# A change to a kernel

A Trainium2 kernel in Tile. Each change is traced through the code before it is run; then its result is given, and at the end why.

## The inputs

From the reference program:

~~~python
D_MODEL = 1024
BATCH = 1
SEQ = 512
DEPTH = 2
GRID_W = 64
CTX_LEN = 256
HEAD_DIM = 64
N_HEADS_A = 8
N_KV_A = 2
N_HEADS_B = 8
N_KV_B = 2
BRANCH_WIDTH = 512
CONV_K = 3
WINDOW = 128
Q_BLOCK = 128
N_BRANCH = 3
N_EXPERTS = 16
EXPERT_HIDDEN = 1024
CAPACITY_FACTOR = 2
ROPE_BASE = 10000.0
EPS = 1e-6
NEG_INF = -1e30
KV_A = N_KV_A * HEAD_DIM
KV_B = N_KV_B * HEAD_DIM
KV_END = 2 * KV_A + 2 * KV_B
OFF_QA = KV_END
OFF_QB = OFF_QA + N_HEADS_A * HEAD_DIM
OFF_CONV = OFF_QB + N_HEADS_B * HEAD_DIM
OFF_GATE = OFF_CONV + 3 * BRANCH_WIDTH
PROJ_WIDTH = OFF_GATE + N_BRANCH * D_MODEL
DEPTH_2 = 1
A_HEAD_DIM = 64
A_HEADS_PER_GROUP = 4
A_GROUPS = ((128, 1), (512, 4), (2048, 16))
A_HEADS = A_HEADS_PER_GROUP * len(A_GROUPS)
A_WIDTH = A_HEADS * A_HEAD_DIM
A_OUT = A_HEADS_PER_GROUP * A_HEAD_DIM
A_ROT_DIM = A_HEAD_DIM // 4
A_ROPE_THETA = 500000.0
B_HEADS = 8
B_NOPE = 64
B_ROPE = 32
B_QK = B_NOPE + B_ROPE
B_V = 64
B_Q_RANK = 512
B_KV_RANK = 256
B_ROPE_THETA = 10000.0
def setup_inputs(seed=0):
    out = dict(first_inputs(seed))
    for name, value in second_inputs(seed + 1).items():
        if name != "x":
            out[name + "_2"] = value
    return out
def setup_inputs(seed=0):
    import zlib
    import numpy as np
    out = dict(_drawn_inputs(seed))
    spreads = {}
    factors = {'g_mix': 3.532,
     'g_ffn': 4.627,
     'qg_a': 8.0,
     'kg_a': 8.0,
     'qg_b': 8.0,
     'kg_b': 8.0,
     'sink_b': 8.0,
     'b_gate_2': 64.0,
     'mla_q_norm_2': 22.68,
     'norm_mix_pre_2': 6.072,
     'mla_kv_norm_2': 8.0,
     'w_o_a_2': 3.127,
     'norm_mix_post_2': 8.0,
     'norm_mlp_pre_2': 8.0,
     'norm_mlp_post_2': 21.702}
    for name, (base, spread) in spreads.items():
        noise = np.random.default_rng([zlib.crc32(name.encode()), seed]).standard_normal(out[name].shape)
        drawn = base * np.exp(spread * noise) if base else spread * noise
        out[name] = __import__('jax').numpy.asarray(drawn.astype(out[name].dtype))
    for name, factor in factors.items():
        out[name] = (out[name] * factor).astype(out[name].dtype)
    return out
~~~

## The kernel

This version passes the check below. Parts that the changes do not touch are left out, as marked.

~~~python
from contextlib import ExitStack
import numpy as np
import concourse.bass as bass
import concourse.tile as tile
from concourse import mybir
F32 = mybir.dt.float32
F32R = mybir.dt.float32r
BF16 = mybir.dt.bfloat16
U32 = mybir.dt.uint32
AF = mybir.ActivationFunctionType
ALU = mybir.AluOpType
AX = mybir.AxisListType.X
PSUM = bass.MemoryType.PSUM
DRAM = bass.MemoryType.DRAM
D = 1024
KD = 8
TL = 512
TC = 256
NE = 16
EPS = 1e-6
MASKED = -(2.0 ** 100)
def shape_constants():
# ... lines 23 to 51 left out
    lat = (r // 64) == (e % 2)
# ... lines 53 to 56 left out
class Kernel:
    def __init__(self, tc, ins, out, dbg=None, stop=None):
        self.tc, self.nc, self.A, self.out = tc, tc.nc, ins, out
        self.dbg = dbg or {}
        self.background, self.later = [], []
        self.ticks, self.period, self.r, self.rp = 0, 1, {}, None
        self.route, self.aff = {}, {}
        self.dbufs = None
        self.stop = stop
    def dump(self, name, ap):
        if name in self.dbg:
            if ap.dtype == F32R:
                ap = ap.bitcast(F32)
            self.nc.sync.dma_start(self.dbg[name], ap)
    def mm3(self, ps, wh, wl, xh, xl, first, last):
        mm = self.nc.tensor.matmul
        mm(ps, wh, xh, start=first, stop=False)
        mm(ps, wh, xl, start=False, stop=False)
        mm(ps, wl, xh, start=False, stop=last)
    def weights(self, parts, n=1024):
# ... lines 77 to 79 left out
        raw = wp.tile([128, 1024], F32, name="raw", tag="raw", bufs=nraw)
        for dst, src in parts:
            nc.sync.dma_start(dst(raw), src)
        h = wp.tile([128, 1024], F32R, name="wh", tag="wh", bufs=nw)
# ... lines 84 to 97 left out
    def fm(self, W, nk, c0, ncol, xh, xl, T, consume, heads=False):
        for g in range(0, ncol, 256):
            gw = min(256, ncol - g)
            nj = gw // 128
            ps = [self.pd.tile([128, 512], F32, name="d", tag="d", bufs=self.dbufs) for _ in range(nj)]
            for ch in range(0, nk, 4):
                ck = min(4, nk - ch)
                if heads:
                    h, l = self.load_w_heads(W, c0 + g, gw)
                else:
                    h, l = self.load_w(W, ch, ck, c0 + g, gw)
                for jj in range(nj):
                    js = slice(jj * 128, jj * 128 + 128)
                    for k in range(ck):
                        self.mm3(ps[jj][:, :T], h[:, k, js], l[:, k, js], xh[:, ch + k, :], xl[:, ch + k, :],
                                 ch + k == 0, ch + k == nk - 1)
                    if ch + ck == nk:
                        consume(g // 128 + jj, ps[jj][:, :T])
                yield
    def accumulators(self, n):
        ps = [self.pd.tile([128, 512], F32, name="d", tag="d", bufs=self.dbufs) for _ in range(min(n, self.nd))]
        return ps + [self.po.tile([128, 512], F32, name="o", tag="o") for _ in range(n - len(ps))]
    def tm(self, W, nk, c0, ncol, xh, xl, T, consume, load=None):
        nt = T // 128
        per = 1024 // ncol
        load = load or self.load_w
        chunks = [(ch, min(per, nk - ch)) for ch in range(0, nk, per)]
        def product(t, ps, ch, ck, h, l):
            ts = slice(t * 128, t * 128 + 128)
            for k in range(ck):
                self.mm3(ps[:, :ncol], xh[:, ch + k, ts], xl[:, ch + k, ts], h[:, k, :], l[:, k, :],
                         ch + k == 0, ch + k == nk - 1)
        if len(chunks) <= 2:
            ws = [load(W, ch, ck, c0, ncol) for ch, ck in chunks]
            for t in range(nt):
                ps = self.pd.tile([128, 512], F32, name="d", tag="d", bufs=self.dbufs)
                for (ch, ck), (h, l) in zip(chunks, ws):
                    product(t, ps, ch, ck, h, l)
                self.flush(3)
                self.later.append([3, consume(t, ps[:, :ncol])])
                if t % 2:
                    yield
            return
        ps = self.accumulators(nt)
        for ch, ck in chunks:
            h, l = load(W, ch, ck, c0, ncol)
            for t in range(nt):
                product(t, ps[t], ch, ck, h, l)
            if ch + ck < nk:
                yield
        self.flush()
        for t in range(nt):
            self.later.append([2, consume(t, ps[t][:, :ncol])])
        yield
    def flush(self, keep=0):
# ... lines 153 to 164 left out
    def do(self, *gens):
        for g in gens:
            for _ in g:
                self.tick()
    def weave(self, dense, att, ratio):
        def step(gen, other):
            try:
                c = next(gen)
            except StopIteration:
                return False
            if gen is dense:
                self.tick()
            while c is not None and not c():
                assert step(other, gen)
            return True
        due, live = 0.0, True
        while step(dense, att):
            due += ratio
            while live and due >= 1:
                due -= 1
                live = step(att, dense)
        while step(att, dense):
            pass
    def rstd(self, r, s, n):
        nc = self.nc
        m = s.shape[1]
        nc.vector.tensor_scalar(r, s, 1.0 / n, EPS, ALU.mult, ALU.add)
        nc.gpsimd.tensor_tensor(r, r, self.mhalf[:, :m], ALU.pow)
    def spread(self, r, T):
        nc = self.nc
        ps = self.pd.tile([128, 512], F32, name="rps", tag="d", bufs=self.dbufs)
        for t in range(T // 128):
            dg = self.sp.tile([128, 128], F32, name="diag", tag="diag", bufs=2)
            nc.vector.tensor_scalar(dg, self.ident, r[:, t:t + 1], None, ALU.mult)
            nc.tensor.matmul(ps[:, t * 128:t * 128 + 128], self.ones, dg, start=True, stop=True)
        rb = (self.rp or self.tp).tile([128, T], F32, name="nr", tag="rstd" if self.rp is None else f"rstd{T}", bufs=1)
        nc.scalar.activation(rb, ps[:, :T], AF.Copy)
        return rb
    def norm(self, x, nk, T, n):
        nc = self.nc
        acc = None
        for k in range(nk):
            sq = self.tp.tile([128, T], F32, name="nsq", tag="tmp", bufs=5)
            nc.scalar.activation(sq, x[:, k, :], AF.Square)
            if acc is None:
                acc = sq
            else:
                nc.vector.tensor_add(acc, acc, sq)
        nt = T // 128
        ps = self.pd.tile([128, 512], F32, name="nps", tag="d", bufs=self.dbufs)
        for t in range(nt):
            nc.tensor.matmul(ps[:, t:t + 1], acc[:, t * 128:t * 128 + 128], self.ones[:, 0:1], start=True, stop=True)
        r = self.sp.tile([128, 4], F32, name="nrc", tag="nrc", bufs=2)
        self.rstd(r[:, :nt], ps[:, :nt], n)
        return self.spread(r, T)
    def split(self, h, l, x):
        self.nc.scalar.activation(h, x, AF.Copy)
        self.nc.vector.tensor_sub(l, x, h)
    def norm_split(self, x, nk, T, A, B, h, l, r=None):
        nc = self.nc
        if r is None:
            r = self.norm(x, nk, T, nk * 128)
        for k in range(nk):
            t = self.tp.tile([128, T], F32, name="xn", tag="tmp", bufs=5)
            nc.vector.scalar_tensor_tensor(t, x[:, k, :], A[:, k:k + 1], r, ALU.mult, ALU.mult)
            if B is None:
                self.split(h[:, k, :], l[:, k, :], t)
            else:
                nc.scalar.activation(h[:, k, :], t, AF.Identity, bias=B[:, k:k + 1])
                nc.vector.scalar_tensor_tensor(l[:, k, :], t, B[:, k:k + 1], h[:, k, :].bitcast(F32), ALU.add,
                                               ALU.subtract)
    def gained(self, x, A, h, l):
        nc = self.nc
        for k in range(x.shape[1]):
            nc.scalar.activation(h[:, k, :], x[:, k, :], AF.Copy, scale=A[:, k:k + 1])
            nc.vector.scalar_tensor_tensor(l[:, k, :], x[:, k, :], A[:, k:k + 1], h[:, k, :].bitcast(F32), ALU.mult,
                                           ALU.subtract)
    def column_rstd(self, x, r):
        nc = self.nc
        T = x.shape[2]
        acc = None
        for k in range(x.shape[1]):
            sq = self.tp.tile([128, T], F32, name="nsq", tag="tmp", bufs=5)
            nc.scalar.activation(sq, x[:, k, :], AF.Square)
            if acc is None:
                acc = sq
            else:
                nc.vector.tensor_add(acc, acc, sq)
        ps = self.pd.tile([128, 512], F32, name="nps", tag="d", bufs=self.dbufs)
# ... lines 254 to 259 stand in the diff
            self.nc.tensor.matmul(ps[:, i:i + 1], a, self.ones[:, 0:1], start=True, stop=True)
    def rows_to_cols(self, rows, n, name):
        nc = self.nc
        ps = self.pd.tile([128, 512], F32, name="cps", tag="d", bufs=self.dbufs)
        nc.tensor.transpose(ps[:, :n], rows[:n, :], self.ident[:n, :n])
        c = self.cp.tile([128, n], F32, name=name, tag=name)
        nc.vector.tensor_copy(c, ps[:, :n])
        return c
    def constants(self):
        nc, A, cp = self.nc, self.A, self.cp
        self.ident = cp.tile([128, 128], F32, name="ident")
        nc.sync.dma_start(self.ident, A["k_ident"])
        self.identr = cp.tile([128, 128], F32R, name="identr")
        nc.vector.tensor_copy(self.identr, self.ident)
        self.identb = cp.tile([128, 128], BF16, name="identb")
        nc.vector.tensor_copy(self.identb, self.ident)
        self.ones = cp.tile([128, 128], F32, name="ones")
        nc.vector.memset(self.ones, 1.0)
        self.mhalf = cp.tile([128, 8], F32, name="mhalf")
        nc.vector.memset(self.mhalf, -0.5)
        self.mask = self.load_masks(cp, 0, 2)
    def load_masks(self, pool, lo, hi):
        nc = self.nc
        m = pool.tile([128, hi - lo, 128], BF16, name="mask")
        for i in range(lo, hi):
            f = self.sp.tile([128, 128], F32, name="mf", tag="diag", bufs=2)
            nc.gpsimd.dma_start(f, self.A["k_mask"][:, i, :])
            nc.vector.tensor_copy(m[:, i - lo, :], f)
        return m
    def load_layer_vectors(self, l):
        nc, A = self.nc, self.A
        rows = self.tp.tile([128, 512], F32, name="rows", tag="hn", bufs=4)[:, :128]
        def ld(r0, ap, n):
            nc.scalar.dma_start(rows[r0:r0 + n, :], ap)
        v = lambda ap: ap.rearrange("(r p) -> r p", p=128)
        ld(0, v(A["b_ada"][l]), 48)
        ld(48, v(A["g_mix"][l]), 8)
        ld(56, v(A["g_ffn"][l]), 8)
        ld(64, A["conv_w"][l].rearrange("j (r p) -> (j r) p", p=128), 12)
        n = 76
        if l == 0:
            ld(76, v(A["c"][0]), 8)
            ld(84, v(A["c_ctx"]), 8)
            n = 92
        return self.rows_to_cols(rows, n, f"vec{l}")
    def silu_cond(self, vec):
        nc = self.nc
        cs = self.cp.tile([128, 8, 2], F32, name="cs")
        for i in range(2):
            nc.scalar.activation(cs[:, :, i], vec[:, 76 + 8 * i:84 + 8 * i], AF.Silu)
        cst = self.cp.tile([128, 8, 4], F32R, name="cst")
        nc.scalar.activation(cst[:, :, 0:2], cs, AF.Copy)
# ... lines 312 to 323 left out
    def drain(self):
        while self.background:
            self.step()
    def ada(self, l, pieces):
        nc = self.nc
        W = self.A["w_ada"][l]
        vec, mod = self.vec[l], self.mod[l]
        for p in pieces:
            s = self.tp.tile([128, 32], F32, name="asum", tag="asum", bufs=2)
            for q in range(4):
                ps = self.pd.tile([128, 512], F32, name="d", tag="d", bufs=self.dbufs)[:4, :256]
                for ch in range(0, 8, 4):
                    h, lo = self.load_w(W, ch, 4, p * 1024 + q * 256, 256)
# ... lines 337 to 360 left out
    def load_transposed(self, src, T, dst):
# ... lines 362 to 365 left out
        for t in range(nt):
            xts.append(self.xt.tile([128, 1024], F32, name="xtok"))
# ... lines 368 to 404 left out
    def head_norm(self, xv, H, gain, t):
        nc, tp = self.nc, self.tp
        W = H * 64
        view = lambda a: a[:, :W].rearrange("p (h d) -> p h d", d=64)
        sq = view(tp.tile([128, 512], F32, name="hsq", tag="hn", bufs=4))
# ... lines 410 to 413 left out
        n = view(tp.tile([128, 512], F32, name="hn", tag="hn", bufs=4))
# ... lines 415 to 425 left out
    def kv_consume(self, gain, kT, V):
        nc = self.nc
        def consume(t, ps):
            raw = self.tp.tile([128, 512], F32, name="kvraw", tag="hn", bufs=4)[:, :256]
# ... lines 430 to 452 left out
    def q_consume(self, gain, qT):
        nc = self.nc
        def consume(t, ps):
            raw = self.tp.tile([128, 512], F32, name="qraw", tag="hn", bufs=4)[:, :256]
# ... lines 457 to 476 left out
        p = self.pp.tile([128, s1 - s0], F32, name="prob", tag="prob", bufs=4)
# ... lines 478 to 486 left out
        pt = self.pt.tile([128, 512], F32, name="ppt", tag="t")
# ... lines 488 to 504 left out
    def attend(self, i, g, qT, kT, V, ckT, cV, lat, sink, oh, ol):
        nc = self.nc
        window = sink is not None
        tiles = [] if not lat else ([t for t in (i - 1, i, i + 1) if 0 <= t < 4] if window else list(range(4)))
        nl = len(tiles) * 128
        s0 = 512 - nl
        qs = slice(i * 128, i * 128 + 128)
        probs = []
        for h in range(4):
            S = self.ps.tile([128, 1024], F32, name="S", tag="S")
# ... lines 515 to 535 left out
    def conv(self, l, xh, xl, T, oh, ol):
        nc = self.nc
        W = self.A["w_in"][l]
        off = 1536
        cw = self.vec[l][:, 64:76]
        for hf in range(2):
            keep = {}
# ... lines 543 to 563 left out
    def branch(self, l, b, xh, xl, T, o, md, g0=0, g1=1024):
# ... lines 565 to 599 left out
    def mixer(self, l, lat, xh, xl, x_dram, md, gd, kvc, sink, xpool, h2d, row0, xL=None):
# ... lines 601 to 604 left out
        W = self.A["w_in"][l]
        kv = {}
# ... lines 607 to 612 left out
            kT = [self.ap.tile([128, 2, T], F32R, name="kT", tag="kT", bufs=3) for _ in range(2)]
            V = [self.ap.tile([128, nt, 128], F32R, name="V", tag="V", bufs=3) for _ in range(2)]
# ... lines 615 to 633 left out
        done = set()
# ... lines 635 to 662 left out
        mh = self.hx.tile([128, 8, T], F32R, name="mh", tag="xh")
        ml = self.hx.tile([128, 8, T], F32R, name="ml", tag="xl")
        self.do(self.last_branch(l, 1, T, ob, gd, md, mh, ml))
        xn = xpool.tile([128, 8, T], F32, name="xn", tag="x")
        if lat:
            self.drain()
# ... lines 669 to 672 left out
            xo = self.tp.tile([128, T], F32, name="xo", tag="tmp", bufs=5)
# ... lines 674 to 679 left out
    def ffn_input(self, l, lat, T, x, h2d, row0):
# ... lines 681 to 683 left out
        A, B = self.mcol(l, i, 4), self.mcol(l, i, 3)
# ... lines 685 to 691 left out
        for hf in range(2):
# ... lines 693 to 701 left out
        acc = self.tp.tile([128, 512], F32, name="acc", tag="oj", bufs=1)[:, :T]
        lg = self.po.tile([128, 512], F32, name="o", tag="o")[:, :nt * NE].rearrange("p (t e) -> p t e", e=NE)
        def put(j):
            sq = acc if j == 0 else self.tp.tile([128, 512], F32, name="sq", tag="tmp", bufs=5)[:, :T]
# ... lines 706 to 713 left out
            ps = self.ps.tile([128, 1024], F32, name="S", tag="S")
# ... lines 715 to 731 left out
                    ps = self.pt.tile([128, 512], F32, name="hpt", tag="t")
# ... lines 733 to 735 left out
                    tok = self.tp.tile([128, 512], F32, name="tok", tag="big", bufs=4)
# ... lines 737 to 748 left out
        pt = self.pd.tile([128, 512], F32, name="apt", tag="d", bufs=self.dbufs)
# ... lines 750 to 768 left out
        pt = self.pd.tile([128, 512], F32, name="rpt", tag="d", bufs=self.dbufs)
# ... lines 770 to 776 left out
        nc, cp = self.nc, self.cp
        rm = cp.tile([128, 2, NE], F32, name="rm", tag="rm")
        nc.sync.dma_start(rm, self.A["k_rows"])
        t = cp.tile([128, 2, NE], F32, name="slot", tag="slot")
# ... lines 781 to 794 left out
    def experts(self, l, xL, xCd, h2d):
        nc, A = self.nc, self.A
        both = l == 0
        with ExitStack() as es:
            P = lambda n, b, **k: self.pool(es, n, b, **k)
# ... lines 800 to 850 left out
                        yl[nm, hl] = yp.tile([128, 1024], F32R, name=nm + "hl"[hl], tag=nm[:2] + "hl"[hl], bufs=bufs)
# ... lines 852 to 916 left out
            self.drain()
            if both:
                nc.sync.dma_start(xCd, xC)
    def pool(self, es, n, b=1, **k):
        if k.get("space") is not DRAM:
            k["reuse_waits"] = "tile"
        return es.enter_context(self.tc.tile_pool(name=n, bufs=b, **k))
# ... lines 924 to 926 left out
        self.tp, self.sp = self.pool(es, "tmp", 2), self.pool(es, "small", 4)
        self.pd, self.ps = self.pool(es, "pd", d, space=PSUM), self.pool(es, "ps", 1, space=PSUM)
        self.pt, self.po = self.pool(es, "pt", t, space=PSUM), self.pool(es, "po", 1, space=PSUM)
    def attention_pools(self, es, **k):
        self.ap, self.pp, self.hp = self.pool(es, "at", **k), self.pool(es, "pp", 2, **k), self.pool(es, "hp", 2, **k)
    def first_block(self):
        nc, A = self.nc, self.A
        dp = self.dp
# ... lines 935 to 942 left out
        self.vec, self.mod = {}, {}
# ... lines 944 to 946 left out
        for l in range(2):
            first = l == 0
            with ExitStack() as es:
# ... lines 950 to 952 left out
                with ExitStack() as e1:
# ... lines 954 to 970 left out
                    lh = self.hx.tile([128, 8, TL], F32R, name="hh", tag="xh")
                    ll = self.hx.tile([128, 8, TL], F32R, name="hl", tag="xl")
                    with ExitStack() as e2:
                        if first:
# ... lines 975 to 985 left out
                            hx = self.pool(e2, "hx0")
                            hh, hl = (hx.tile([128, 8, TC], F32R, name="hC" + c) for c in "hl")
                        else:
                            xc0 = self.op.tile([128, 8, TC], F32, name="xC", tag="o")
                            nc.sync.dma_start(xc0, xCd)
                            hh, hl = (self.ap.tile([128, 8, TC], F32R, name="hC" + c, tag="qT", bufs=2) for c in "hl")
# ... lines 992 to 1012 left out
                if first:
                    with ExitStack() as e1:
# ... lines 1015 to 1018 left out
                        hh = self.hx.tile([128, 8, TC], F32R, name="hh", tag="xh")
                        hl = self.hx.tile([128, 8, TC], F32R, name="hl", tag="xl")
# ... lines 1021 to 1025 left out
                        self.drain()
# ... lines 1027 to 1057 left out
    def turn_heads(self, src, dst, n):
        nc = self.nc
        for lo in range(0, n, 4):
            hi = min(n, lo + 4)
            w = src(lo).shape[1]
            pt = self.pt.tile([128, 512], F32, name="tpt", tag="t")
            for i in range(lo, hi):
                c = (i - lo) * 128
                nc.tensor.transpose(pt.bitcast(F32R)[:w, c:c + 128], src(i), self.identr)
            p = pt[:w, :(hi - lo) * 128].rearrange("p (i f) -> p i f", f=128)
            if lo == 0:
                nc.scalar.activation(dst(lo, hi), p, AF.Copy)
            else:
                nc.vector.tensor_copy(dst(lo, hi), p)
    def dilated_heads(self, jp, hh, hl, pool, r, r8, parts):
        nc = self.nc
        W = self.A["w_in_2"]
        if "k" in parts:
            self.heads2 = (pool.tile([128, 6, TL], F32R, name="qT2", tag="qT2"),
                           pool.tile([128, 6, 2, TL], F32R, name="kT2", tag="kT2"),
                           pool.tile([128, 4, 3, 4, 64], F32R, name="V2", tag="V2"))
        qT, kT, V = self.heads2
        def rotated(t, ps, scale):
            raw = self.tp.tile([128, 512], F32, name="draw", tag="hn", bufs=4)[:, :384]
# ... lines 1082 to 1092 left out
        def k(t, ps):
            v = rotated(t, ps, r)
            for c in range(0, 6, 2):
# ... lines 1096 to 1100 left out
                dst = kT[:, c:c + 2, :, t * 128:t * 128 + 128].rearrange("p h x f -> p (h x) f")
                self.turn_heads(lambda i: hl_[:, i].rearrange("p a d -> p (a d)"), lambda lo, hi: dst, 4)
        def val(t, ps):
            raw = self.tp.tile([128, 512], F32, name="vraw", tag="hn", bufs=4)[:, :384]
# ... lines 1105 to 1108 left out
        for nm in parts:
# ... lines 1110 to 1112 left out
            if nm == "v":
                ps.append(self.pt.tile([128, 512], F32, name="vps", tag="t"))
            else:
                ps.append(self.ps.tile([128, 1024], F32, name="S", tag="S"))
# ... lines 1117 to 1128 left out
        pt = self.pt.tile([128, 512], F32, name="ppt", tag="t")
# ... lines 1130 to 1140 left out
    def join_head(self, o, par, oh, ol, turned=False):
        nc = self.nc
        m, c = slice(64 * par, 64 * par + 64), slice(64 - 64 * par, 128 - 64 * par)
        f = self.tp.tile([128, 512], F32, name="oj", tag="oj", bufs=1)
        nc.scalar.activation(f[m], o[c], AF.Copy)
        nc.vector.tensor_add(f[m], f[m], o[m])
        f, oh, ol = f[m], oh[m], ol[m]
        if turned:
            f = f.rearrange("p (c j) -> p c j", c=4)
            oh, ol = (a.rearrange("p (j c) -> p c j", c=4) for a in (oh, ol))
        nc.scalar.activation(oh, f, AF.Copy)
        nc.vector.tensor_sub(ol, f, oh)
    def dilated_attend(self, par, qT, kT, V, oh, ol, ready):
        nc = self.nc
        probs = []
        for c in range(4):
            cs = slice(c * 128, c * 128 + 128)
            S = self.ps.tile([128, 1024], F32, name="S", tag="S")
# ... lines 1159 to 1164 left out
            probs.append(self.softmax_head(S, 0, 768, None))
            yield
        yield ready
        o = self.po.tile([128, 512], F32, name="o", tag="o")
        for n in range(6):
            g, k0 = (0, n * 128) if n < 4 else (n - 3, 512 + (n - 4) * 128)
            blocks = [p[:, k0:k0 + 128] for p in probs]
            vs = [V[:, n if g == 0 else c, g, par * 2:par * 2 + 2].rearrange("p a d -> p (a d)") for c in range(4)]
# ... lines 1173 to 1175 left out
        self.join_head(o, par, oh, ol, True)
        yield
    def gate2(self, a, hh, hl, rb, gd):
        nc = self.nc
        def put(j, ps):
            g = self.tp.tile([128, TL], F32, name="g2", tag="tmp", bufs=5)
            nc.vector.tensor_mul(g, ps, rb)
            nc.scalar.activation(g, g, AF.Tanh, scale=0.5, bias=self.hb[:, a * 8 + j:a * 8 + j + 1])
            nc.sync.dma_start(gd[a][:, j, :], g)
        return self.fm(self.A["w_in_2"], 8, 3104 + a * 1024, 1024, hh, hl, TL, put)
    def mla_latents(self, hh, hl, r, vec, kpe, rq, rk, ld):
        nc, W = self.nc, self.A["w_in_2"]
        for c0, n, off, rr in ((2304, 4, 24, rq), (2816, 2, 28, rk)):
            acc = self.tp.tile([128, TL], F32, name="lacc", tag="lacc", bufs=1)
            def put(j, ps):
                sq = self.tp.tile([128, TL], F32, name="lsq", tag="tmp", bufs=5) if j else acc
                nc.scalar.activation(sq, ps, AF.Square)
                if j:
                    nc.vector.tensor_add(acc, acc, sq)
                h, l = (self.tp.tile([128, TL], F32R, name="lt", tag="tmp", bufs=5) for _ in range(2))
                g = vec[:, off + j:off + j + 1]
                nc.scalar.activation(h, ps, AF.Copy, scale=g)
                nc.vector.scalar_tensor_tensor(l, ps, g, h.bitcast(F32), ALU.mult, ALU.subtract)
                nc.sync.dma_start(ld[0][:, off - 24 + j, :], h.bitcast(F32))
                nc.sync.dma_start(ld[1][:, off - 24 + j, :], l.bitcast(F32))
            yield from self.fm(W, 8, c0, n * 128, hh, hl, TL, put)
            ps = self.pd.tile([128, 512], F32, name="lps", tag="d", bufs=self.dbufs)
            for t in range(4):
                nc.tensor.matmul(ps[:, t:t + 1], acc[:, t * 128:t * 128 + 128], self.ones[:, 0:1], start=True, stop=True)
            nc.vector.tensor_mul(rr, ps[:, :4], r)
            nc.vector.tensor_mul(rr, rr, r)
            self.rstd(rr, rr, n * 128)
            nc.vector.tensor_mul(rr, rr, r)
            yield
        ps = self.pd.tile([128, 512], F32, name="d", tag="d", bufs=self.dbufs)
        h, l = self.load_w(W, 0, 8, 3072, 32)
        for k in range(8):
            self.mm3(ps[:32, :], h[:, k], l[:, k], hh[:, k, :], hl[:, k, :], k == 0, k == 7)
        kr = self.tp.tile([128, 512], F32, name="kr", tag="tmp", bufs=5)
        nc.scalar.activation(kr[:32], ps[:32, :], AF.Copy)
        pt = self.pd.tile([128, 512], F32, name="kpt", tag="d", bufs=self.dbufs)
        for t in range(4):
            nc.tensor.transpose(pt[:, t * 32:t * 32 + 32], kr[:32, t * 128:t * 128 + 128], self.ident[:32, :32])
        nc.vector.tensor_mul(kpe, pt[:, :128].rearrange("p (t d) -> p t d", d=32), r[:, :, None].to_broadcast([128, 4, 32]))
# ... lines 1220 to 1257 stand in the diff
        probs = []
# ... lines 1259 to 1265 stand in the diff
            nc.vector.tensor_scalar(nm, nm, scale, None, ALU.mult)
            p = self.pp.tile([128, 512], F32, name="prob3", tag="prob", bufs=6)
            nc.scalar.activation(p, S, AF.Exp, bias=nm, scale=scale, accum_out=ls)
            nc.vector.reciprocal(ls, ls)
            nc.vector.tensor_scalar(p, p, ls, None, ALU.mult)
            probs.append(p)
            yield
        o = self.po.tile([128, 512], F32, name="o", tag="o")
        for t in range(4):
# ... lines 1275 to 1282 stand in the diff
        gd = [self.dp.tile([128, 8, TL], F32, name=f"g2d{i}") for i in range(2)]
# ... lines 1284 to 1289 stand in the diff
            self.nd = 3
            self.pd, self.pt = self.pool(es, "pd", 3, space=PSUM), self.pool(es, "pt", 2, space=PSUM)
            self.po = self.pool(es, "po", 1, space=PSUM)
            rows = self.tp.tile([128, 512], F32, name="rows2", tag="tmp", bufs=5)[:, :128]
            n = 0
            for nm in ("norm_mix_pre_2", "b_gate_2", "mla_q_norm_2", "mla_kv_norm_2", "norm_mix_post_2",
                       "norm_mlp_pre_2", "norm_mlp_post_2"):
                r = A[nm].shape[0] // 128
                nc.scalar.dma_start(rows[n:n + r, :], A[nm].rearrange("(r p) -> r p", p=128))
                n += r
            vec = self.rows_to_cols(rows, n, "vec2")
            self.hb = self.cp.tile([128, 16], F32, name="hb")
            nc.vector.tensor_scalar(self.hb, vec[:, 8:24], 0.5, None, ALU.mult)
            with ExitStack() as e1:
                op = self.pool(e1, "o2")
                hx, kp = self.pool(e1, "hx"), self.pool(e1, "rope2")
# ... lines 1306 to 1310 left out
                kpe = kp.tile([128, 4, 32], F32, name="kpe")
                rr = kp.tile([128, 5, 4], F32, name="rr")
                rx, rt, r8, rq, rk = (rr[:, i] for i in range(5))
                hh = hx.tile([128, 8, TL], F32R, name="hh", tag="xh")
                hl = hx.tile([128, 8, TL], F32R, name="hl", tag="xl")
                self.gained(x, vec[:, 0:8], hh, hl)
                self.column_rstd(x, rr[:, 0:2])
                nc.vector.tensor_scalar(r8, rt, 0.125, None, ALU.mult)
                rb = self.spread(rx, TL)
                nc.sync.dma_start(xd, x)
                oA = op.tile([128, 2, 2, TL], F32R, name="oA")
                with ExitStack() as e2:
                    self.pp = self.pool(e2, "pp", 2)
                    ap = self.pool(e2, "at2")
                    self.ps = self.pool(e2, "ps", 1, space=PSUM)
                    done = set()
                    def attend(jp):
                        for par in range(2):
                            yield from self.dilated_attend(par, *self.heads2, oA[:, 0, jp], oA[:, 1, jp],
                                                           lambda: jp in done)
                    def beside(jp):
                        yield from self.dilated_heads(jp, hh, hl, ap, rt, r8, "v")
                        done.add(jp)
                        if jp == 0:
                            yield from self.mla_latents(hh, hl, rx, vec, kpe, rq, rk, ld)
# ... lines 1336 to 1342 stand in the diff
                    ap = self.pool(e2, "at3")
                    self.pp = self.pool(e2, "pp", 2)
# ... lines 1345 to 1365 stand in the diff
                def mix_b(j, ps):
                    t = self.tp.tile([128, TL], F32, name="gb", tag="tmp", bufs=5)
                    nc.sync.dma_start(t, gd[1][:, j, :])
                    old = self.tp.tile([128, TL], F32, name="ga", tag="tmp", bufs=5)
                    nc.sync.dma_start(old, ad[:, j, :])
                    nc.vector.scalar_tensor_tensor(t, t, 1.0, ps, ALU.add, ALU.mult)
                    nc.vector.tensor_add(t, t, old)
# ... lines 1373 to 1390 stand in the diff
                    def act(j, ps):
                        t = self.tp.tile([128, TL], F32, name="fr", tag="tmp", bufs=5)
                        nc.scalar.activation(t, ps, AF.Relu)
                        nc.vector.scalar_tensor_tensor(t, ps, 0.0, t, ALU.max, ALU.mult)
                        self.split(uh[:, j, :], ul[:, j, :], t)
                    def add(j, ps):
                        if g == 0:
# ... lines 1398 to 1428 stand in the diff
            self.dp = self.pool(es, "dram", space=DRAM)
            self.xlp = self.pool(es, "xl")
            if self.stop == "second":
                x = self.xlp.tile([128, 8, TL], F32, name="xL", tag="x")
                self.cp_init = ExitStack()
                with ExitStack() as e:
                    self.open_dense(e)
                    self.constants()
                    self.xt = self.pool(e, "xt", 6)
                    for _ in self.load_transposed(self.A["x"][0], TL, x):
                        pass
                self.second_block(x)
                return
            x = self.first_block()
            if self.stop is None:
                self.second_block(x)
NAMES = ["x", "c", "ctx", "c_ctx", "w_ada", "b_ada", "g_mix", "g_ffn", "w_in", "qg_a", "kg_a", "qg_b", "kg_b",
         "sink_b", "conv_w", "w_branch", "w_out", "w_router", "w_e_gate", "w_e_up", "w_e_down", "norm_mix_pre_2",
         "w_in_2", "b_gate_2", "mla_q_norm_2", "mla_w_uq_2", "mla_kv_norm_2", "mla_w_ukv_2", "w_o_a_2", "w_o_b_2",
         "w_out_2", "norm_mix_post_2", "norm_mlp_pre_2", "w_ff1_2", "w_ff2_2", "norm_mlp_post_2"]
def kernel(**inputs):
    import concourse.bacc as bacc
    from concourse.bass_utils import run_bass_kernel_spmd
# ... lines 1452 to 1458 left out
    out = nc.dram_tensor("out0", (1, TL, D), F32, kind="ExternalOutput").ap()
# ... lines 1460 to 1463 left out
~~~

## The check

Each version is built for the chip and then run in the instruction-level simulator with its race detector on. The run must end, and the outputs must be finite and agree with the reference within bounds. A version can fail by a data race, a semaphore race, a deadlock, NaN or inf, wrong values, a read of memory that it has not written, or a refusal by the build. The simulator fills memory that was never written with NaN and refuses most reads of bytes that still belong to an earlier tile. Tile gives a tile its slot at its first write; tiles of one tag take their slots in the order in which the code first writes them, while other ready work may be reordered; a deadlock over slots is found when the kernel is built.

## Change 1, to the kernel above

~~~diff
--- before.py
+++ after.py
@@ -254,6 +254,10 @@
         self.fold(ps, acc)
         n = r.shape[1] * r.shape[2]
         self.rstd(r.rearrange("p a t -> p (a t)"), ps[:, :n], x.shape[1] * 128)
+    def column(self, acc, r):
+        ps = self.pd.tile([128, 512], F32, name="nps", tag="d", bufs=self.dbufs)
+        self.fold(ps, acc)
+        self.rstd(r, ps[:, :4], D)
     def fold(self, ps, acc):
         for i in range(8):
             a = acc[:, i * 128:i * 128 + 128] if i < 4 else acc[:, i - 4::4]
@@ -1220,38 +1224,33 @@
         for t in range(4):
             self.small_rotary(kpe[:, t:t + 1, :], self.rope_m, t, 16)
         yield
-    def mla_heads(self, hg, qn, kn, kpe, rq, rk, pool, hx):
+    def mla_heads(self, n, qn, kn, kpe, rq, rk, pool, hx, heads):
         nc, A = self.nc, self.A
-        qT = hx.tile([128, 2, 4, TL], F32R, name="mq", tag="xh")[:96]
-        kT = hx.tile([128, 2, 4, TL], F32R, name="mk", tag="xl")[:96]
-        V = pool.tile([128, 4, 2, 4, 64], F32R, name="mv", tag="mv", bufs=2)
-        self.heads2 = qT, kT, V
-        def place(v, dst, t):
-            x = self.tp.tile([128, 2, 4, 96], F32R, name="mhl", tag="big", bufs=2)
+        qk = hx.tile([128, 2, 4, TL], F32R, name="mqk", tag=("xh", "xl")[n % 2])
+        V = pool.tile([128, 4, 4, 64], F32R, name="mv", tag="mv", bufs=2)
+        def place(v, w, t):
+            x = self.tp.tile([128, 2, 2, 96], F32R, name="mhl", tag="big", bufs=2)
             nc.scalar.activation(x[:, 0], v, AF.Copy)
             nc.vector.tensor_sub(x[:, 1], v, x[:, 0])
-            for i in range(2):
-                self.turn_heads(lambda h: x[:, i, h], lambda lo, hi: dst[:, i, :, t * 128:t * 128 + 128], 4)
+            self.turn_heads(lambda i: x[:, i // 2, i % 2], lambda lo, hi: qk[:96, w, :, t * 128:t * 128 + 128], 4)
         def q(t, ps):
-            raw = self.tp.tile([128, 512], F32, name="mraw", tag="hn", bufs=4)[:, :384]
+            raw = self.tp.tile([128, 512], F32, name="mraw", tag="hn", bufs=4)[:, :192]
             nc.scalar.activation(raw, ps, AF.Copy, scale=rq[:, t:t + 1])
             v = raw.rearrange("p (h d) -> p h d", d=96)
             self.small_rotary(v[:, :, 64:96], self.rope_m, t, 16)
-            place(v, qT, t)
+            place(v, 0, t)
         def kv(t, ps):
             raw = self.tp.tile([128, 512], F32, name="mraw", tag="hn", bufs=4)
-            nc.scalar.activation(raw, ps, AF.Copy, scale=rk[:, t:t + 1])
-            r = raw.rearrange("p (h d) -> p h d", d=128)
-            kf = self.tp.tile([128, 512], F32, name="mkf", tag="hn", bufs=4)[:, :384]
-            kf = kf.rearrange("p (h d) -> p h d", d=96)
+            r, kf = (raw[:, c:c + w].rearrange("p (h d) -> p h d", h=2) for c, w in ((0, 256), (256, 192)))
+            nc.scalar.activation(raw[:, :256], ps, AF.Copy, scale=rk[:, t:t + 1])
             nc.gpsimd.tensor_copy(kf[:, :, :64], r[:, :, :64])
-            nc.gpsimd.tensor_copy(kf[:, :, 64:], kpe[:, t, None, :].to_broadcast([128, 4, 32]))
-            place(kf, kT, t)
-            v = r[:, :, 64:].rearrange("p (g a) d -> p g a d", a=2)
-            nc.scalar.activation(V[:, t, :, 0::3], v, AF.Copy)
-            nc.vector.tensor_sub(V[:, t, :, 1:3], v, V[:, t, :, 0::3])
-        yield from self.tm(A["mla_w_ukv_2"], 2, hg * 512, 512, *kn, TL, kv)
-        yield from self.tm(A["mla_w_uq_2"], 4, hg * 384, 384, *qn, TL, q)
+            nc.gpsimd.tensor_copy(kf[:, :, 64:], kpe[:, t, None, :].to_broadcast([128, 2, 32]))
+            place(kf, 1, t)
+            nc.scalar.activation(V[:, t, 0::3], r[:, :, 64:], AF.Copy)
+            nc.vector.tensor_sub(V[:, t, 1:3], r[:, :, 64:], V[:, t, 0::3])
+        yield from self.tm(A["mla_w_ukv_2"], 2, n * 256, 256, *kn, TL, kv)
+        yield from self.tm(A["mla_w_uq_2"], 4, n * 192, 192, *qn, TL, q)
+        heads.append((qk[:96, 0], qk[:96, 1], V))
     def mla_attend(self, h, qT, kT, V, oh, ol):
         nc = self.nc
         scale = 96.0 ** -0.5
@@ -1259,7 +1258,7 @@
         for i in range(4):
             S = self.ps.tile([128, 512], F32, name="S3", tag="S3", bufs=2)
             qs = slice(i * 128, i * 128 + 128)
-            self.mm3(S, qT[:, 0, h, qs], qT[:, 1, h, qs], kT[:, 0, h], kT[:, 1, h], True, True)
+            self.mm3(S, qT[:, h, qs], qT[:, 2 + h, qs], kT[:, h], kT[:, 2 + h], True, True)
             st = self.sp.tile([128, 4], F32, name="st", tag="st")
             nm, ls = st[:, 0:1], st[:, 1:2]
             nc.vector.tensor_reduce(nm, S, axis=AX, op=ALU.max, negate=True)
@@ -1275,8 +1274,8 @@
             if t:
                 yield
             self.pv_chunk([p[:, t * 128:t * 128 + 128] for p in probs], o,
-                          [V[:, t, h // 2, h % 2 * 2:h % 2 * 2 + 2].rearrange("p a d -> p (a d)")], t == 0, t == 3)
-        self.join_head(o, h % 2, oh, ol)
+                          [V[:, t, h * 2:h * 2 + 2].rearrange("p a d -> p (a d)")], t == 0, t == 3)
+        self.join_head(o, h, oh, ol)
         yield
     def second_block(self, x):
         nc, A = self.nc, self.A
@@ -1284,6 +1283,7 @@
         ld = [self.dp.tile([128, 6, TL], F32, name=f"l2d{i}") for i in range(2)]
         ad = self.dp.tile([128, 8, TL], F32, name="a2d")
         xd = self.dp.tile([128, 8, TL], F32, name="x2d")
+        hd = self.dp.tile([TL, D], F32, name="h2t")
         with ExitStack() as es:
             self.wps = [(self.pool(es, "w", 3), 2, 3)]
             self.tp, self.sp = self.pool(es, "tmp", 2), self.pool(es, "small", 4)
@@ -1336,7 +1336,7 @@
                         yield from self.gate2(jp, hh, hl, rb, gd)
                     for jp in range(2):
                         self.do(self.dilated_heads(jp, hh, hl, ap, rt, r8, "kq"))
-                        self.weave(beside(jp), attend(jp), (20 / 24, 20 / 16)[jp])
+                        self.weave(beside(jp), attend(jp), (20 / 24, 20 / 13)[jp])
                     self.dump("oa2", oA)
                 oB = self.xlp.tile([128, 2, 4, TL], F32R, name="oB", tag="x")
                 with ExitStack() as e2:
@@ -1345,21 +1345,27 @@
                     self.ps = self.pool(e2, "ps", 1, space=PSUM)
                     lat = [ap.tile([128, 6, TL], F32R, name=f"lat{i}") for i in range(2)]
                     for i in range(2):
-                        nc.sync.dma_start(lat[i].bitcast(F32), ld[i])
+                        nc.gpsimd.dma_start(lat[i].bitcast(F32), ld[i])
                     qn, kn = ([t[:, c0:c1] for t in lat] for c0, c1 in ((0, 4), (4, 6)))
-                    def attend(hg):
-                        for h in range(4):
-                            c = hg * 2 + h // 2
-                            yield from self.mla_attend(h, *self.heads2, oB[:, 0, c], oB[:, 1, c])
+                    done, heads = set(), []
+                    def attend():
+                        for h in range(8):
+                            yield lambda: len(heads) > h // 2
+                            yield from self.mla_attend(h % 2, *heads[h // 2], oB[:, 0, h // 2], oB[:, 1, h // 2])
+                            done.add(h)
+                    def beside():
+                        yield from self.mla_heads(1, qn, kn, kpe, rq, rk, ap, hx, heads)
+                        yield from self.fm(A["w_o_a_2"], 2, 0, 1024, oA[:, 0], oA[:, 1], TL, mix_a)
+                        for n in (2, 3):
+                            yield lambda: n * 2 - 3 in done
+                            yield from self.mla_heads(n, qn, kn, kpe, rq, rk, ap, hx, heads)
                     def mix_a(j, ps):
                         t = self.tp.tile([128, TL], F32, name="ga", tag="tmp", bufs=5)
                         nc.sync.dma_start(t, gd[0][:, j, :])
                         nc.vector.scalar_tensor_tensor(t, t, 1.0, ps, ALU.add, ALU.mult)
                         nc.sync.dma_start(ad[:, j, :], t)
-                    self.do(self.mla_heads(0, qn, kn, kpe, rq, rk, ap, hx))
-                    self.weave(self.fm(A["w_o_a_2"], 2, 0, 1024, oA[:, 0], oA[:, 1], TL, mix_a), attend(0), 32 / 4)
-                    self.do(self.mla_heads(1, qn, kn, kpe, rq, rk, ap, hx))
-                    self.do(attend(1))
+                    self.do(self.mla_heads(0, qn, kn, kpe, rq, rk, ap, hx, heads))
+                    self.weave(beside(), attend(), 2)
                     self.dump("ob2", oB)
                 mh = hx.tile([128, 8, TL], F32R, name="mh", tag="xh")
                 ml = hx.tile([128, 8, TL], F32R, name="ml", tag="xl")
@@ -1373,18 +1379,54 @@
                     self.split(mh[:, j, :], ml[:, j, :], t)
                 self.do(self.fm(A["w_o_b_2"], 4, 0, 1024, oB[:, 0], oB[:, 1], TL, mix_b))
                 h = self.xlp.tile([128, 8, TL], F32, name="mix", tag="x")
-                self.do(self.fm(A["w_out_2"], 8, 0, 1024, mh, ml, TL,
-                                lambda j, ps: nc.scalar.activation(h[:, j, :], ps, AF.Copy, scale=0.5)))
-                self.dump("mix2", h)
-                self.post(h, vec[:, 30:38], xd)
-                self.dump("h2mid", h)
-            nc.sync.dma_start(xd, h)
+                acc = self.tp.tile([128, TL], F32, name="acc", tag="lacc", bufs=1)
+                hg = self.cp.tile([128, 8], F32, name="hg")
+                nc.vector.tensor_scalar(hg, vec[:, 30:38], 0.5, None, ALU.mult)
+                def mixed(j, ps):
+                    sq = self.tp.tile([128, TL], F32, name="sq", tag="tmp", bufs=5) if j else acc
+                    nc.scalar.activation(sq, ps, AF.Square, scale=0.5)
+                    if j:
+                        nc.vector.tensor_add(acc, acc, sq)
+                    nc.scalar.activation(h[:, j, :], ps, AF.Copy, scale=hg[:, j:j + 1])
+                self.do(self.fm(A["w_out_2"], 8, 0, 1024, mh, ml, TL, mixed))
+                rm = self.cp.tile([128, 4], F32, name="rm")
+                self.column(acc, rm)
+                rb = self.spread(rm, TL)
             with ExitStack() as e1:
                 hx, fp, gp = self.pool(e1, "hx"), self.pool(e1, "ff"), self.pool(e1, "hid", 2)
-                hh = hx.tile([128, 8, TL], F32R, name="hh")
-                hl = hx.tile([128, 8, TL], F32R, name="hl")
-                self.norm_split(h, 8, TL, vec[:, 38:46], None, hh, hl)
+                pu = self.pool(e1, "pu", 2, space=PSUM)
+                hh = hx.tile([128, 8, TL], F32R, name="hh", tag="xh")
+                hl = hx.tile([128, 8, TL], F32R, name="hl", tag="xl")
+                for k in range(8):
+                    xo = self.tp.tile([128, TL], F32, name="xo", tag="tmp", bufs=5)
+                    nc.sync.dma_start(xo, xd[:, k, :])
+                    nc.vector.tensor_mul(h[:, k, :], h[:, k, :], rb)
+                    nc.vector.tensor_add(h[:, k, :], h[:, k, :], xo)
+                    self.gained(h[:, k:k + 1], vec[:, 38 + k:39 + k], hh[:, k:k + 1], hl[:, k:k + 1])
+                self.dump("h2mid", h)
                 ff = fp.tile([128, 8, TL], F32, name="ff")
+                r2 = self.cp.tile([128, 2, 4], F32, name="r2")
+                self.column_rstd(h, r2)
+                r2 = r2[:, 0]
+                keep = []
+                def tokens():
+                    for t in range(4):
+                        for hf in range(2):
+                            pt = self.pt.tile([128, 512], F32, name="hpt", tag="t")
+                            for j in range(4):
+                                nc.tensor.transpose(pt[:, j * 128:j * 128 + 128], h[:, hf * 4 + j, t * 128:t * 128 + 128],
+                                                    self.ident)
+                            o = self.tp.tile([128, 512], F32, name="htok", tag="hn", bufs=4)
+                            nc.scalar.activation(o, pt, AF.Copy)
+                            nc.sync.dma_start(hd[t * 128:t * 128 + 128, hf * 512:hf * 512 + 512], o)
+                            yield
+                    keep.append(self.xlp.tile([128, 4, 1024], F32, name="htok", tag="x"))
+                    nc.sync.dma_start(keep[0], hd.rearrange("(t p) f -> p t f", p=128))
+                    yield
+                self.background, self.ticks, self.period = [tokens()], -4, 1
+                acc = self.tp.tile([128, TL], F32, name="acc", tag="lacc", bufs=1)
+                gff = vec[:, 46:54]
+                turned = []
                 for g in range(4):
                     uh = gp.tile([128, 8, TL], F32R, name="uh", tag="uh")
                     ul = gp.tile([128, 8, TL], F32R, name="ul", tag="ul")
@@ -1398,31 +1440,43 @@
                             nc.vector.tensor_copy(ff[:, j, :], ps)
                         else:
                             nc.vector.tensor_add(ff[:, j, :], ff[:, j, :], ps)
+                        if g < 3:
+                            return
+                        sq = self.tp.tile([128, TL], F32, name="sq", tag="tmp", bufs=5) if j else acc
+                        nc.scalar.activation(sq, ff[:, j, :], AF.Square)
+                        if j:
+                            nc.vector.tensor_add(acc, acc, sq)
+                        nc.scalar.activation(ff[:, j, :], ff[:, j, :], AF.Copy, scale=gff[:, j:j + 1])
+                        if j % 4 < 3:
+                            return
+                        turned[:] = [(self.pt, self.pt, pu, pu)[t].tile([128, 512], F32, name="fpt", tag="ttuu"[t], bufs=2)
+                                     for t in range(4)]
+                        for t in range(4):
+                            for i in range(4):
+                                nc.tensor.transpose(turned[t][:, i * 128:i * 128 + 128],
+                                                    ff[:, j - 3 + i, t * 128:t * 128 + 128], self.ident)
+                        if j == 3:
+                            for t in range(4):
+                                nc.scalar.activation(ff[:, t, :], turned[t], AF.Copy)
                     self.do(self.fm(A["w_ff1_2"], 8, g * 1024, 1024, hh, hl, TL, act))
+                    if g == 3:
+                        self.drain()
                     self.do(self.fm(A["w_ff2_2"][g * 1024:g * 1024 + 1024], 8, 0, 1024, uh, ul, TL, add))
-                self.dump("ff2", ff)
-                self.post(ff, vec[:, 46:54], xd)
-                for t in range(4):
-                    tok = self.tp.tile([128, 1024], F32, name="otok", tag="big", bufs=2)
-                    for hf in range(2):
-                        pt = self.pd.tile([128, 512], F32, name="d", tag="d", bufs=self.dbufs)
-                        for j in range(4):
-                            nc.tensor.transpose(pt[:, j * 128:j * 128 + 128], ff[:, hf * 4 + j, t * 128:t * 128 + 128],
-                                                self.ident)
-                        if hf == 0:
-                            nc.scalar.activation(tok[:, :512], pt, AF.Copy)
-                        else:
-                            nc.vector.tensor_copy(tok[:, 512:], pt)
-                    nc.sync.dma_start(self.out[0, t * 128:t * 128 + 128, :], tok)
-    def post(self, m, g, xd):
-        nc = self.nc
-        r = self.norm(m, 8, TL, D)
-        for k in range(8):
-            xo = self.tp.tile([128, TL], F32, name="xo", tag="tmp", bufs=5)
-            nc.sync.dma_start(xo, xd[:, k, :])
-            t = self.tp.tile([128, TL], F32, name="pn", tag="tmp", bufs=5)
-            nc.vector.tensor_mul(t, m[:, k, :], r)
-            nc.vector.scalar_tensor_tensor(m[:, k, :], t, g[:, k:k + 1], xo, ALU.mult, ALU.add)
+                ps = self.po.tile([128, 512], F32, name="o", tag="o")
+                self.fold(ps, acc)
+                q = self.cp.tile([128, 2, 4], F32, name="q")
+                nc.vector.tensor_mul(q[:, 0], r2, r2)
+                nc.vector.tensor_mul(q[:, 1], q[:, 0], q[:, 0])
+                nc.vector.tensor_mul(q[:, 1], q[:, 1], ps[:, :4])
+                self.rstd(q[:, 1], q[:, 1], D)
+                nc.vector.tensor_mul(q[:, 1], q[:, 1], q[:, 0])
+                htok = keep[0]
+                for hf in (1, 0):
+                    for t in range(4):
+                        o = htok[:, t, hf * 512:hf * 512 + 512]
+                        nc.vector.scalar_tensor_tensor(o, turned[t] if hf else ff[:, t, :], q[:, 1, t:t + 1], o,
+                                                       ALU.mult, ALU.add)
+                        nc.sync.dma_start(self.out[0, t * 128:t * 128 + 128, hf * 512:hf * 512 + 512], o)
     def run(self):
         with ExitStack() as es:
             self.cp = self.pool(es, "const")
~~~

### Trace

1. The hunks in order.
- `column`: one `d` PSUM tile, `fold`, `rstd` on four columns.
- `mla_heads`: two heads per call. One `qk` tile in tag `xh` or `xl`, `V` as [128,4,4,64], `x` as [128,2,2,96], and `raw` shared with `kf`.
- `mla_attend`: indices `h` and `2 + h`, V slice `h * 2`.
- `hd`: new DRAM tile [512,1024].
- Weave ratio 20/13. Loads of `lat` move to `nc.gpsimd`. `attend` and `beside` are woven through `done` and `heads`.
- Mix output: gain and sum of squares in `mixed`, then `rm`, `rb`.
- FFN input: un-normalised `gained`, `r2`, background `tokens`, pool `pu`.
- `add`: square, gain and transposes at g = 3. The tail uses `q`, `turned`, `htok`. `post` is removed.

2. `fold` writes ps columns 0..7, and for i < 4 it uses `acc[:, i * 128:i * 128 + 128]`. Column t therefore holds the sums of tokens 128t..128t+127, token on partition. `column` reads `ps[:, :4]`, a written subset. Each matmul is a single group with `start=True` in one bank. The Trainium skill's PSUM page says the flag clears status bits and not data, so earlier columns survive.

3. Weight shapes in `tm`. For ukv, ncol 256 gives per 4, so chunks = [(0,2)], 512 columns. For uq, ncol 192 gives per 5, so chunks = [(0,4)], 768 of 1024 columns. Offsets `n * 256` and `n * 192` end at 1024 and 768, which are 8·128 and 8·96. `load_w` is left out, but it already takes ncol as a parameter. Both calls take the short path, and `q` and `kv` are plain functions, so their instructions are emitted when `consume(t, ...)` is evaluated. `heads.append` after both calls therefore follows every write.

4. `place`: `x[:, i // 2, i % 2]` gives high0, high1, low0, low1, each [128,96]. `turn_heads` finds w = 96 and writes `qk[:96, w, :, t*128..]`, where the lambda's `w` is the argument of `place`, 0 for q and 1 for k. The destination is [96,4,128], as is p. `mm3(S, qT[:, h, qs], qT[:, 2 + h, qs], kT[:, h], kT[:, 2 + h], ...)` pairs high and low correctly.

5. Does `kf` overlap `r` inside `raw`? `r` takes columns 0..255 and `kf` 256..447, disjoint and within 512. ScalarE writes the first range, GpSimd fills d 0..63 and 64..95 of `kf`, and `place` reads both. The kpe broadcast to [128,2,32] has the right head count. No byte of `kf` is unwritten. GpSimd touches SBUF only.

6. V: `0::3` selects slots 0 and 3, and `1:3` slots 1 and 2. Head 0 reads slots 0:2 (high, low) and head 1 reads 2:4 (low, high). `join_head` adds both 64-row halves, so either order is right, and its par is h in {0,1}. Callers pass `h % 2`, `heads[h // 2]` and `oB[:, 0, h // 2]`, which match heads 2n and 2n+1.

7. Slots of `hx`: n = 0,1,2,3 take xh, xl, xh, xl, 16 KiB each as before. Can n = 2 claim xh before heads 0 and 1 are emitted? `yield lambda: n * 2 - 3 in done` asks for 1 in done, and `done.add(1)` follows the last instruction of head 1. n = 3 asks for 3, covering heads 2 and 3. The two `mv` slots turn over at the same points. `hh` and `hl` have their last reads emitted in the first e2 block, before n = 0 and n = 1.

8. Can `weave` hit its assertion? When dense waits for 1 in done, heads has length 2, so attend passes h = 0 and 1, adds 1, then asks `len(heads) > 1`, true. When dense waits for 3, heads has length 3 and attend's request at h = 4 is true. If attend asks first at h = 2, dense advances through `mla_heads(1)`. At h = 4, done already holds 3. At h = 6, n = 3's condition is met. Neither generator ends while the other needs it, and no generator is resumed while executing. This closes.

9. Buffers held across yields: attend holds four `prob` of six and one `o`; dense holds weights, and the `qk` and `V` of step 7. `tpt` and `ppt` share the two `t` banks, but each is written and read within one emitted piece. The `fm` call has nk = 2, so its accumulators do not cross a yield. No slot cycle appears.

10. `lat` through GpSimd is F32 to bitcast F32, without a cast. Each is a tracked tile dependency on `ld`, and issue order is not relied on.

11. Mix math: `Square, scale=0.5` accumulates (ps/2)². h is ps times half of `vec[:, 30:38]`. `rm` is the reciprocal rms of ps/2, and h·rb + xo equals the old `post`. Vector offsets run 8, 24, 28, 30, 38, 46, 54, so slices 30:38, 38:46 and 46:54 are right. `rb` lives in `self.tp`, which outlives e1. `rm` in `cp` may share a tag with the router's `rm`; that tile's use is over. `acc` in `lacc` has one slot, whose latent users are finished; `mixed` runs before the name is rebound.

12. FFN math: with r2 left out, relu² output is short by r2², so true ff = r2²·ff'. The tail forms q0 = r2², q1 = r2⁴·Σff'², applies `rstd` with D, then multiplies by q0. Epsilon stays exact. The sum uses `ff` before the gain. `r2[:, 0]` has the token-block layout of step 2.

13. `column_rstd(h, r2)` passes [128,2,4], eight columns, all written by `fold`. `r2 = r2[:, 0]` leaves [128,4].

14. PSUM total in the FFN: pd 3, pt 2, po 1, pu 2, which is 8 banks; `ps` was closed with e2. At j = 3 the four `turned` tiles take both t and both u slots and are copied out. At j = 7 they are reused after those copies. `self.drain()` before the last ff2 product ends the `hpt` users. Accumulators sit in pd banks, separate from the transposes.

15. Overwriting `ff[:, t, :]` for t = 0..3 at j = 3: chunks 0..3 have been squared, scaled and transposed by earlier emitted instructions, so WAR ordering is tracked. Chunks 4..7 are untouched. Afterwards hf = 0 reads `ff[:, t]` and hf = 1 reads `turned[t]`, channels 512..1023. The tail reads one PSUM tensor per VectorE instruction.

16. `htok` goes into `xlp` tag x, one slot, held by h. Could its first write wait on later readers of h? All h readers (the in-place `tensor_mul` and `tensor_add`, gained, `column_rstd`, eight groups of transposes) are emitted before `keep.append`. Eight writes to `hd` cover 4×2 blocks, the whole tile, and the read view `(t p) f -> p t f` is on the DRAM side. `tick` and `step` are left out; `drain` loops until the background is empty, so `keep[0]` exists.

17. SBUF: `mv` falls from 16 to 8 KiB, `big` shrinks, `otok` goes. hx 32, ff 16 and hid 64 KiB are unchanged, and the new const tiles are tiny.

18. Weighing: the riskiest access is the reuse of xh/xl by `qk` for n = 2, 3, closed by `yield lambda: n * 2 - 3 in done`. Next is `htok` over h, closed by the emission order in `tokens` and the drain. No fault was found; the forecast is a pass, with residual doubt over the omitted helpers.

Verdict before the run: it passes the check (chance of passing: 84 in 100).

### Result

The version passed the check.

## Why change 1 passed

A near version deadlocked:

~~~text
DeadlockException: Deadlock detected!
Tile mk_29404 (needed by I-29432, InstActivation from kernel.py::1073) is waiting for a slot of tag 'xl' of pool 'hx' (bufs=1); all of that tag's slots are held by mk_28929.
Tile tpt_29456 (needed by I-29457, InstMatmult from kernel.py::1070) is waiting for a slot of tag 't' of pool 'pt' (bufs=2); all of that tag's slots are held by tpt_29427, tpt_29433.
Tile ga_30437 (needed by I-30438, InstDMACopy from kernel.py::1377) is waiting for a slot of tag 'tmp' of pool 'tmp' (bufs=5); all of that tag's slots are held by ga_30389, ga_30409, gb_30387, gb_30407, gb_30435.
[cut]
~~~

From that version to this one (the hunks that bear on the fault; 2 others are left out):

~~~diff
--- before.py
+++ after.py
@@ -1225,36 +1225,31 @@
             self.small_rotary(kpe[:, t:t + 1, :], self.rope_m, t, 16)
         yield
-    def mla_heads(self, hg, qn, kn, kpe, rq, rk, pool, hx, heads):
+    def mla_heads(self, n, qn, kn, kpe, rq, rk, pool, hx, heads):
         nc, A = self.nc, self.A
-        qT = hx.tile([128, 2, 4, TL], F32R, name="mq", tag="xh")[:96]
-        kT = hx.tile([128, 2, 4, TL], F32R, name="mk", tag="xl")[:96]
-        V = pool.tile([128, 4, 2, 4, 64], F32R, name="mv", tag="mv", bufs=2)
-        def place(v, dst, t):
-            x = self.tp.tile([128, 2, 4, 96], F32R, name="mhl", tag="big", bufs=2)
+        qk = hx.tile([128, 2, 4, TL], F32R, name="mqk", tag=("xh", "xl")[n % 2])
+        V = pool.tile([128, 4, 4, 64], F32R, name="mv", tag="mv", bufs=2)
+        def place(v, w, t):
+            x = self.tp.tile([128, 2, 2, 96], F32R, name="mhl", tag="big", bufs=2)
             nc.scalar.activation(x[:, 0], v, AF.Copy)
             nc.vector.tensor_sub(x[:, 1], v, x[:, 0])
-            for i in range(2):
-                self.turn_heads(lambda h: x[:, i, h], lambda lo, hi: dst[:, i, :, t * 128:t * 128 + 128], 4)
+            self.turn_heads(lambda i: x[:, i // 2, i % 2], lambda lo, hi: qk[:96, w, :, t * 128:t * 128 + 128], 4)
         def q(t, ps):
-            raw = self.tp.tile([128, 512], F32, name="mraw", tag="hn", bufs=4)[:, :384]
+            raw = self.tp.tile([128, 512], F32, name="mraw", tag="hn", bufs=4)[:, :192]
             nc.scalar.activation(raw, ps, AF.Copy, scale=rq[:, t:t + 1])
             v = raw.rearrange("p (h d) -> p h d", d=96)
             self.small_rotary(v[:, :, 64:96], self.rope_m, t, 16)
-            place(v, qT, t)
+            place(v, 0, t)
         def kv(t, ps):
             raw = self.tp.tile([128, 512], F32, name="mraw", tag="hn", bufs=4)
-            nc.scalar.activation(raw, ps, AF.Copy, scale=rk[:, t:t + 1])
-            r = raw.rearrange("p (h d) -> p h d", d=128)
-            kf = self.tp.tile([128, 512], F32, name="mkf", tag="hn", bufs=4)[:, :384]
-            kf = kf.rearrange("p (h d) -> p h d", d=96)
+            r, kf = (raw[:, c:c + w].rearrange("p (h d) -> p h d", h=2) for c, w in ((0, 256), (256, 192)))
+            nc.scalar.activation(raw[:, :256], ps, AF.Copy, scale=rk[:, t:t + 1])
             nc.gpsimd.tensor_copy(kf[:, :, :64], r[:, :, :64])
-            nc.gpsimd.tensor_copy(kf[:, :, 64:], kpe[:, t, None, :].to_broadcast([128, 4, 32]))
-            place(kf, kT, t)
-            v = r[:, :, 64:].rearrange("p (g a) d -> p g a d", a=2)
-            nc.scalar.activation(V[:, t, :, 0::3], v, AF.Copy)
-            nc.vector.tensor_sub(V[:, t, :, 1:3], v, V[:, t, :, 0::3])
-        yield from self.tm(A["mla_w_ukv_2"], 2, hg * 512, 512, *kn, TL, kv)
-        yield from self.tm(A["mla_w_uq_2"], 4, hg * 384, 384, *qn, TL, q)
-        heads.append((qT, kT, V))
+            nc.gpsimd.tensor_copy(kf[:, :, 64:], kpe[:, t, None, :].to_broadcast([128, 2, 32]))
+            place(kf, 1, t)
+            nc.scalar.activation(V[:, t, 0::3], r[:, :, 64:], AF.Copy)
+            nc.vector.tensor_sub(V[:, t, 1:3], r[:, :, 64:], V[:, t, 0::3])
+        yield from self.tm(A["mla_w_ukv_2"], 2, n * 256, 256, *kn, TL, kv)
+        yield from self.tm(A["mla_w_uq_2"], 4, n * 192, 192, *qn, TL, q)
+        heads.append((qk[:96, 0], qk[:96, 1], V))
     def mla_attend(self, h, qT, kT, V, oh, ol):
         nc = self.nc
@@ -1356,9 +1351,13 @@
                     def attend():
                         for h in range(8):
-                            yield lambda: len(heads) > h // 4
-                            yield from self.mla_attend(h % 4, *heads[h // 4], oB[:, 0, h // 2], oB[:, 1, h // 2])
+                            yield lambda: len(heads) > h // 2
+                            yield from self.mla_attend(h % 2, *heads[h // 2], oB[:, 0, h // 2], oB[:, 1, h // 2])
+                            done.add(h)
                     def beside():
+                        yield from self.mla_heads(1, qn, kn, kpe, rq, rk, ap, hx, heads)
                         yield from self.fm(A["w_o_a_2"], 2, 0, 1024, oA[:, 0], oA[:, 1], TL, mix_a)
-                        yield from self.mla_heads(1, qn, kn, kpe, rq, rk, ap, hx, heads)
+                        for n in (2, 3):
+                            yield lambda: n * 2 - 3 in done
+                            yield from self.mla_heads(n, qn, kn, kpe, rq, rk, ap, hx, heads)
                     def mix_a(j, ps):
                         t = self.tp.tile([128, TL], F32, name="ga", tag="tmp", bufs=5)
~~~

The easiest place to break is slot reuse in pool `hx`. Tags `xh` and `xl` have one slot each, and the woven attention is still reading earlier heads. The new code gives each two-head `mqk` one tag, `("xh", "xl")[n % 2]`. Pairs 0 and 1 therefore coexist. Before pair 2 or 3 is written, `yield lambda: n * 2 - 3 in done` makes `weave` emit head 1 or head 3 to its `done.add(h)`, the last reader of the slot being taken.

The near version held four heads in `mq` and `mk`, filling both tags, and `beside` called `mla_heads(1, ...)` right after the `w_o_a_2` product with no wait. That product yields 4 times. At ratio 2 this allows 8 attention steps, against 9 per head (one wait, four scores, three yields between chunks, one end). So the second `mk` came before most reads of the first in code order. The message shows this: `mk_29404` waits for `xl`, held by `mk_28929`.

Rule, from the code's design and the message: a one-slot tag's next tile must be written after the old tile's last reader in code order where that reader, or work it waits for, needs a slot of a tag whose slots are all held by work waiting for the new tile, as with the two `t` slots here. The new version without the gate was not run.

On a chip. No chip run of this version is shown, and a pass in the simulator leaves that open.

The trace in hindsight. The forecast was right. Step 7 decided it by matching n = 2 and n = 3 to heads 1 and 3, and step 8 showed that the waits cannot block each other. The recounts hold: 16 KiB per `hx` tile, `mv` from 16 to 8 KiB, 8 PSUM banks, vector slices at 30, 38 and 46. Step 3 rested on the unseen `load_w`, step 16 on the unseen `tick` and `step`, and step 11 guessed that `rm` may share a tag. The result settles those doubts for the build and the simulator only.

To carry over. When a producer of operand tiles is woven beside their consumer, list each single-slot tag and check that a wait on the consumer's progress makes the old tile's last reader come before the new tile's first write in code order.
